# A change to a kernel

A Trainium2 kernel in Tile for eight cores. Each change is traced through the code before it is run; then its result is given, and at the end why.

## The inputs

From the reference program:

~~~python
D_MODEL = 1024
BATCH = 1
SEQ = 2048
DEPTH = 1
MEM_LEN = 256
GLA_HEADS = 4
GLA_DK = D_MODEL // 16
GLA_DV = D_MODEL // 8
GLA_KW = GLA_HEADS * GLA_DK
GLA_WIDTH = GLA_HEADS * GLA_DV
GLA_GATE_RANK = 16
GLA_TAU = 16.0
GLA_CHUNK = 64
CONV_CH = D_MODEL // 4
CONV_WIDTH = 3
XA_HEADS = 4
XA_DH = D_MODEL // 16
XA_WIDTH = XA_HEADS * XA_DH
MIX_WIDTH = GLA_WIDTH + CONV_CH + XA_WIDTH
IN_SIZES = (GLA_KW, GLA_KW, GLA_WIDTH, GLA_WIDTH, GLA_GATE_RANK,
            CONV_CH, CONV_CH, CONV_CH, XA_WIDTH)
IN_COLS = sum(IN_SIZES)
D_FF = 4 * D_MODEL
LN_EPS = 1e-5
RMS_EPS = 1e-6
kernel_name = "hybrid_gla_shortconv_memxattn_deepnorm"
_drawn_inputs = setup_float32
def setup_float32(seed: int = 0) -> dict:
    key = jax.random.key(0)
    ks = jax.random.split(key, 20)
    f32 = jnp.float32
    beta = (8.0 * DEPTH) ** -0.25
    def nrm(k, shape, scale):
        return jax.random.normal(k, shape, f32) * scale
    L = DEPTH
    return {
        "x": jax.random.normal(ks[0], (BATCH, SEQ, D_MODEL), f32),
        "mem": jax.random.normal(ks[1], (BATCH, MEM_LEN, D_MODEL), f32),
        "w_in": nrm(ks[2], (L, D_MODEL, IN_COLS), D_MODEL ** -0.5),
        "w_gate_up": nrm(ks[3], (L, GLA_GATE_RANK, GLA_KW), GLA_GATE_RANK ** -0.5),
        "b_gate": nrm(ks[4], (L, GLA_KW), 0.1),
        "conv_w": nrm(ks[5], (L, CONV_WIDTH, CONV_CH), CONV_WIDTH ** -0.5),
        "gla_norm_g": 1.0 + nrm(ks[6], (L, GLA_DV), 0.02),
        "w_mem_kv": nrm(ks[7], (L, D_MODEL, 2 * XA_WIDTH), D_MODEL ** -0.5),
        "w_out": nrm(ks[8], (L, MIX_WIDTH, D_MODEL), beta * MIX_WIDTH ** -0.5),
        "ln1_g": 1.0 + nrm(ks[9], (L, D_MODEL), 0.02),
        "ln1_b": nrm(ks[10], (L, D_MODEL), 0.02),
        "w_ff1": nrm(ks[11], (L, D_MODEL, D_FF), D_MODEL ** -0.5),
        "w_ff2": nrm(ks[12], (L, D_FF, D_MODEL), beta * D_FF ** -0.5),
        "ln2_g": 1.0 + nrm(ks[13], (L, D_MODEL), 0.02),
        "ln2_b": nrm(ks[14], (L, D_MODEL), 0.02),
    }
def setup_float32(seed=0):
    import zlib
    import numpy as np
    out = dict(_drawn_inputs(seed))
    spreads = {}
    factors = {'b_gate': 6.1,
     'gla_norm_g': 22.899,
     'ln1_g': 2.734,
     'ln1_b': 2.766,
     'ln2_g': 7.522,
     'ln2_b': 7.883,
     'mem': 3.957,
     'w_mem_kv': 3.886}
    for name, (base, spread) in spreads.items():
        noise = np.random.default_rng([zlib.crc32(name.encode()), seed]).standard_normal(out[name].shape)
        drawn = base * np.exp(spread * noise) if base else spread * noise
        out[name] = __import__('jax').numpy.asarray(drawn.astype(out[name].dtype))
    for name, factor in factors.items():
        out[name] = (out[name] * factor).astype(out[name].dtype)
    return out
def setup_inputs():
    return {k: jnp.asarray(v).astype(jnp.bfloat16) for k, v in setup_float32(0).items()}
~~~

## The kernel

This version passes the check below. Lines that stand in the diff are not repeated here, as marked.

~~~python
# ... lines 1 to 8 stand in the diff
AX = mybir.AxisListType
R = 8
ALPHA = 2.0 ** 0.25
LN_EPS = 1e-5
RMS_EPS = 1e-6
BIG = 1e30
ALL = ("core_a", "core_b", "hbm")
Q0, K0, V0, G0, A0, CB0, CC0, CH0, XQ0 = 0, 256, 512, 1024, 1536, 1552, 1808, 2064, 2320
PAY_A, PAY_H, PAY_KV, PAY = 256, 260, 264, 392
def input_shard_spec():
    return {"x": (None, ALL, None), "w_mem_kv": (None, None, ALL)}
def rank_table():
    t = np.zeros((R, 80), np.float32)
    for r in range(R):
# ... lines 23 to 29 stand in the diff
    nc = tc.nc
    groups = [list(range(R))]
    x = ins["x"][0]
    mem = ins["mem"][0]
    w_in, w_gate, b_gate = ins["w_in"][0], ins["w_gate_up"][0], ins["b_gate"]
    conv_w, gla_g, w_kv = ins["conv_w"][0], ins["gla_norm_g"], ins["w_mem_kv"][0]
# ... lines 36 to 56 stand in the diff
        vecs = keep.tile([128, 25], F32, name="vecs")
        xs = keep.tile([128, 2, 1024], BF16, name="xs")
# ... lines 59 to 66 stand in the diff
            mems = p1.tile([128, 2, 1024], BF16, name="mems")
# ... lines 68 to 121 stand in the diff
                    T.transpose(b[:, k * 128:(k + 1) * 128], src[:, t, k * 128:(k + 1) * 128], ident[:])
                for h in range(2):
                    (V.tensor_copy if (h + eng) % 2 == 0 else S.copy)(
                        out=dst[:, h * 4:h * 4 + 4, t * 128:(t + 1) * 128],
# ... lines 126 to 165 stand in the diff
                for k in range(8):
# ... lines 167 to 191 stand in the diff
            for t in range(2):
                for hp in range(2):
# ... lines 194 to 199 stand in the diff
                    T.matmul(bu[:, hp * 256:(hp + 1) * 256], lhsT=kut[:, t, hp, :], rhs=vt[:, t, hp * 256:(hp + 1) * 256],
                             start=(t == 0), stop=(t == 1))
            bur = bu[:].rearrange("p (h c) -> p h c", h=2)
# ... lines 203 to 245 stand in the diff
                    for i in range(4):
# ... lines 247 to 253 stand in the diff
                                 start=True, stop=True)
                        if i >= 2:
# ... lines 256 to 282 stand in the diff
            for hp in range(2):
                for mt in range(2):
                    T.transpose(bt[:, (hp * 2 + mt) * 128:(hp * 2 + mt + 1) * 128],
                                mkc[:, mt, 2 * hp:2 * hp + 2, :].rearrange("p h d -> p (h d)"), ident[:])
            btv = bt[:, 0:512].rearrange("p (h m) -> p h m", h=2)
            V.tensor_copy(out=mkpad[0:64, :, 0, :], in_=btv[0:64])
            S.copy(out=mkpad[64:128, :, 1, :], in_=btv[64:128])
            recv = rec[:, 4:8, PAY_KV:PAY].rearrange("p h (m d) -> p m h d", m=2)
            for par in range(2):
                for mt in range(2):
                    G.tensor_copy(out=mvpad[:, mt, par::2, par * 64:(par + 1) * 64], in_=recv[:, mt, par::2, :])
            recA = p1.tile([128, 8, 2], F32, name="recA")
            V.tensor_tensor(out=recA[:], in0=rec[:, :, PAY_A:PAY_A + 2], in1=rec[:, :, PAY_A + 2:PAY_A + 4], op=ALU.add)
            tmp = p1.tile([128, 2, 8, 8], F32, name="tmp")
            tabM = tab[:, 0:64].rearrange("p (j i) -> p j i", j=8)
            Lw = p1.tile([128, 2, 8], F32, name="Lw")
            for hp in range(2):
# ... lines 300 to 327 stand in the diff
                for hp in range(2):
                    b = bank()
                    T.matmul(b[:], lhsT=xq[:, hp, t * 128:(t + 1) * 128], rhs=mkpad[:, hp].rearrange("p a m -> p (a m)"),
                             start=True, stop=True)
                    V.tensor_reduce(out=nm[:, t, 2 * hp:2 * hp + 2], in_=b[:].rearrange("p (a m) -> p a m", a=2), axis=AX.X, op=ALU.max)
                    V.tensor_scalar(out=nm[:, t, 2 * hp:2 * hp + 2], in0=nm[:, t, 2 * hp:2 * hp + 2], scalar1=-0.125, scalar2=None, op0=ALU.mult)
                    for a in range(2):
                        h = 2 * hp + a
                        S.activation(out=pr[:, t, h], in_=b[:, a * 256:(a + 1) * 256], func=ACT.Exp, scale=0.125,
                                     bias=nm[:, t, h:h + 1], accum_out=ss[:, t, h:h + 1])
# ... lines 338 to 350 stand in the diff
                for a in range(2):
                    for mt in range(2):
# ... lines 353 to 378 stand in the diff
            for h in range(8):
                nc.sync.dma_start(out=wf2[h][:], in_=wf2r[:, h * 4:(h + 1) * 4, :])
            for i, n in enumerate(("ln1_g", "ln1_b", "ln2_g", "ln2_b")):
                nc.sync.dma_start(out=lnb[:, i, :], in_=ins[n][:, :].to_broadcast([128, 1024]))
            rr = p2.tile([128, 2, 1024], F32, name="rr")
# ... lines 384 to 420 stand in the diff
                        cc_ = c4 * 4 + c
                        for k in range(8):
                            T.matmul(b[:, c * 128:(c + 1) * 128], lhsT=wf1[:, k, cc_ * 128:(cc_ + 1) * 128],
                                     rhs=x1T[:, k, t * 128:(t + 1) * 128], start=(k == 0), stop=(k == 7))
                    hr = p2.tile([128, 512], BF16, name="hr", bufs=2)
# ... lines 426 to 448 stand in the diff
~~~

## The check

Each version is built for the chip and then run in the instruction-level simulator with its race detector on. The run must end, and the outputs must be finite and agree with the reference within bounds. A version can fail by a data race, a semaphore race, a deadlock, NaN or inf, wrong values, a read of memory that it has not written, or a refusal by the build. The simulator fills memory that was never written with NaN and refuses most reads of bytes that still belong to an earlier tile. Tile gives a tile its slot at its first write; tiles of one tag take their slots in the order in which the code first writes them, while other ready work may be reordered; a deadlock over slots is found when the kernel is built.

## Change 1, to the kernel above

~~~diff
--- before.py
+++ after.py
@@ -1,8 +1,10 @@
 import numpy as np
 from concourse import bass, mybir
 from concourse import tile
+from concourse.replica_groups import get_cc_xor_peer_info
 F32 = mybir.dt.float32
 BF16 = mybir.dt.bfloat16
+I8 = mybir.dt.int8
 U8 = mybir.dt.uint8
 ACT = mybir.ActivationFunctionType
 ALU = mybir.AluOpType
@@ -23,7 +25,7 @@
         for j in range(R):
             for i in range(R):
                 t[r, j * R + i] = 1.0 if j < i < r else 0.0
-            t[r, 64 + j] = 0.0 if j < r else -1e30
+            t[r, 64 + j] = 0.0 if j < r else 1e30
             t[r, 72 + j] = 1.0 if j == r - 1 else 0.0
     return t
 def kernel(tc: tile.TileContext, ins: dict, outs: list) -> None:
@@ -36,21 +38,14 @@
     w_out, w_ff1, w_ff2 = ins["w_out"][0], ins["w_ff1"][0], ins["w_ff2"][0]
     out = outs[0][0]
     table = nc.inline_tensor(rank_table())
-    eye = nc.inline_tensor(np.eye(128, dtype=np.float32))
-    tri = np.zeros((128, 2, 64), np.float32)
-    for s in range(128):
-        for b in range(2):
-            for t in range(64):
-                tri[s, b, t] = 1.0 if s <= b * 64 + t else 0.0
-    tri_d = nc.inline_tensor(tri.reshape(128, 128))
     V, S, G, T = nc.vector, nc.scalar, nc.gpsimd, nc.tensor
     with (
         tc.sbuf_pool(name="keep", bufs=1) as keep,
         tc.psum_pool(name="ps", bufs=8) as ps,
+        tc.manual_schedule(engines={mybir.EngineType.PE}),
     ):
         def bank(dt=F32):
             return ps.tile([128, 512 if dt == F32 else 1024], dt, name="bank", tag="bank")
-        pid = nc.partition_id()
         wo = keep.tile([128, 8, 1024], BF16, name="wo")
         wf1 = keep.tile([128, 8, 4096], BF16, name="wf1")
         ident = keep.tile([128, 128], BF16, name="ident")
@@ -59,8 +54,6 @@
         yT = keep.tile([128, 8, 256], BF16, name="yT")
         epsl = keep.tile([128, 1], F32, name="epsl")
         epsr = keep.tile([128, 1], F32, name="epsr")
-        V.memset(epsl[:], LN_EPS)
-        V.memset(epsr[:], RMS_EPS)
         with tc.sbuf_pool(name="ph1", bufs=1) as p1:
             win = p1.tile([128, 8, 2576], BF16, name="win")
             xT = p1.tile([128, 8, 256], BF16, name="xT")
@@ -68,54 +61,69 @@
             memT = p1.tile([128, 8, 256], BF16, name="memT")
             wkv = p1.tile([128, 8, 64], BF16, name="wkv")
             wg = p1.tile([128, 256], BF16, name="wg")
+            aT = p1.tile([128, 256], BF16, name="aT")
             vraw = p1.tile([128, 128], BF16, name="vraw")
             tab = p1.tile([128, 80], F32, name="tab")
-            mask = p1.tile([128, 128], U8, name="mask")
+            mask = p1.tile([128, 128], I8, name="mask")
             onesd = p1.tile([128, 128], BF16, name="onesd")
             ones = p1.tile([128, 256], F32, name="ones")
+            V.memset(wg[:], 0.0)
+            V.memset(aT[:], 0.0)
+            V.memset(aT[32:33, :], 1.0)
+            V.memset(vraw[:], 0.0)
+            G.memset(ident[:], 1.0)
+            G.affine_select(out=ident[:], in_=ident[:], compare_op=ALU.is_equal, fill=0.0, base=0,
+                            pattern=[[-1, 128]], channel_multiplier=1)
             xr = x.rearrange("(t p) d -> p t d", p=128)
             nc.sync.dma_start(out=xs[:, 0, :], in_=xr[:, 0, :])
             nc.scalar.dma_start(out=xs[:, 1, :], in_=xr[:, 1, :])
+            nc.scalar.dma_start(out=wg[0:16, :], in_=w_gate[:, :])
+            nc.scalar.dma_start(out=wg[32:33, :], in_=b_gate[:, :])
             wir = w_in.rearrange("(k p) c -> p k c", p=128)
             def load_w(c0, c1):
                 nc.sync.dma_start(out=win[:, :, c0:c1], in_=wir[:, :, c0:c1])
             load_w(A0, CC0)
             load_w(K0, V0)
-            load_w(V0, G0)
-            load_w(CC0, XQ0)
-            load_w(Q0, K0)
+            load_w(V0, V0 + 256)
+            load_w(V0 + 256, G0)
             nc.sync.dma_start(out=mems[:], in_=mem.rearrange("(t p) d -> p t d", p=128))
             nc.sync.dma_start(out=wkv[:], in_=w_kv.rearrange("(k p) c -> p k c", p=128))
-            load_w(G0, A0)
+            load_w(CC0, CH0)
+            load_w(CH0, XQ0)
+            load_w(Q0, K0)
             load_w(XQ0, 2576)
+            load_w(G0, G0 + 256)
+            load_w(G0 + 256, A0)
             wor = w_out.rearrange("(k p) c -> p k c", p=128)
-            for h in range(2):
-                nc.sync.dma_start(out=wo[:, :, h * 512:(h + 1) * 512], in_=wor[:, :, h * 512:(h + 1) * 512])
+            for h in range(4):
+                nc.sync.dma_start(out=wo[:, :, h * 256:(h + 1) * 256], in_=wor[:, :, h * 256:(h + 1) * 256])
             wf1r = w_ff1.rearrange("(k p) c -> p k c", p=128)
-            for h in range(8):
-                nc.sync.dma_start(out=wf1[:, :, h * 512:(h + 1) * 512], in_=wf1r[:, :, h * 512:(h + 1) * 512])
+            for h in range(16):
+                nc.sync.dma_start(out=wf1[:, :, h * 256:(h + 1) * 256], in_=wf1r[:, :, h * 256:(h + 1) * 256])
             wf2r = w_ff2.rearrange("(k p) c -> p k c", p=128)
-            G.dma_start(out=ident[:], in_=eye[:, :])
-            V.memset(vraw[:], 0.0)
-            V.memset(wg[:], 0.0)
-            G.dma_start(out=wg[0:16, :], in_=w_gate[:, :])
+            pid = nc.gpsimd.partition_id()
             G.dma_start(out=vraw[0:8, :], in_=ins["ln1_g"][:, :].rearrange("o (k p) -> (o k) p", p=128))
             G.dma_start(out=vraw[8:16, :], in_=ins["ln1_b"][:, :].rearrange("o (k p) -> (o k) p", p=128))
-            G.dma_start(out=vraw[16:18, :], in_=b_gate.rearrange("o (k p) -> (o k) p", p=128))
-            G.dma_start(out=vraw[18:24, :], in_=conv_w.rearrange("w (k p) -> (w k) p", p=128))
-            G.dma_start(out=vraw[24:25, :], in_=gla_g[:, :])
-            G.dma_start(out=mask[:], in_=tri_d[:, :])
+            G.dma_start(out=vraw[16:22, :], in_=conv_w.rearrange("w (k p) -> (w k) p", p=128))
+            G.dma_start(out=vraw[22:23, :], in_=gla_g[:, :])
             G.dma_start(out=tab[:], in_=table[bass.ds(pid, 1), :].to_broadcast([128, 80]))
             V.memset(onesd[:], 1.0 / 128)
             V.memset(ones[:], 1.0)
+            V.memset(epsl[:], LN_EPS)
+            V.memset(epsr[:], RMS_EPS)
             qpad = p1.tile([128, 2, 4, 2, 64], BF16, name="qpad")
             qipad = p1.tile([128, 2, 2, 256], BF16, name="qipad")
             mkpad = p1.tile([128, 2, 2, 256], BF16, name="mkpad")
             mvpad = p1.tile([128, 2, 4, 128], BF16, name="mvpad")
             sc0 = p1.tile([128, 4, 4, 64], BF16, name="sc0")
             sc1 = p1.tile([128, 4, 2, 64], BF16, name="sc1")
-            for t_ in (qpad, qipad, mkpad, mvpad, sc0, sc1):
+            u = p1.tile([128, 2, 258], BF16, name="u")
+            V.memset(u[:, :, 0:2], 0.0)
+            for t_ in (qpad, qipad, sc0, sc1, mkpad, mvpad):
                 G.memset(t_[:], 0.0)
+            G.memset(mask[:], 1.0)
+            G.affine_select(out=mask[:], in_=mask[:], compare_op=ALU.is_ge, fill=0.0, base=0,
+                            pattern=[[1, 128]], channel_multiplier=-1)
             def transpose_in(dst, src, t, eng):
                 b = bank(BF16)
                 for k in range(8):
@@ -126,40 +134,38 @@
                         in_=b[:, h * 512:(h + 1) * 512].rearrange("p (k c) -> p k c", k=4))
             transpose_in(xT, xs, 0, 0)
             transpose_in(xT, xs, 1, 0)
-            bv = bank(BF16)
-            T.transpose(bv[:, 0:128], vraw[:], ident[:])
-            V.tensor_copy(out=vecs[:], in_=bv[:, 0:25])
-            g1v, b1v, bgv, cwv, gnv = (vecs[:, 0:8], vecs[:, 8:16], vecs[:, 16:18], vecs[:, 18:24], vecs[:, 24:25])
             def zt(b, j, c0):
                 for k in range(8):
                     T.matmul(b[:, j * 256:(j + 1) * 256], lhsT=win[:, k, c0:c0 + 128], rhs=xT[:, k, :],
                              start=(k == 0), stop=(k == 7))
-            aT = p1.tile([128, 256], BF16, name="aT")
             ba = bank()
             zt(ba, 0, A0)
-            V.tensor_copy(out=aT[:], in_=ba[:, 0:256])
+            V.tensor_copy(out=aT[0:32, :], in_=ba[0:32, 0:256])
             kT = p1.tile([128, 2, 256], BF16, name="kT")
             bk = bank()
             zt(bk, 0, K0)
-            zt(bk, 1, K0 + 128)
             bg = bank()
             for hp in range(2):
                 T.matmul(bg[:, hp * 256:(hp + 1) * 256], lhsT=wg[:, hp * 128:(hp + 1) * 128], rhs=aT[:],
                          start=True, stop=True)
-            ab = p1.tile([128, 2, 256], F32, name="ab")
-            mn = p1.tile([128, 2, 256], F32, name="mn")
-            for hp in range(2):
-                S.activation(out=ab[:, hp, :], in_=bg[:, hp * 256:(hp + 1) * 256], func=ACT.Abs, bias=bgv[:, hp:hp + 1])
-                V.tensor_scalar(out=mn[:, hp, :], in0=bg[:, hp * 256:(hp + 1) * 256], scalar1=bgv[:, hp:hp + 1],
-                                scalar2=0.0, op0=ALU.add, op1=ALU.min)
-            S.activation(out=ab[:], in_=ab[:], func=ACT.Exp, scale=-1.0)
-            S.activation(out=ab[:], in_=ab[:], func=ACT.Ln, bias=1.0)
-            V.tensor_tensor(out=mn[:], in0=mn[:], in1=ab[:], op=ALU.subtract)
-            Bc = p1.tile([128, 2, 256], F32, name="Bc")
-            for hp in range(2):
-                V.tensor_tensor_scan(out=Bc[:, hp, :], data0=ones[:], data1=mn[:, hp, :], initial=0.0,
+            zt(bk, 1, K0 + 128)
+            sp = p1.tile([128, 2, 256], F32, name="sp")
+            S.activation(out=sp[:].rearrange("p h t -> p (h t)"), in_=bg[:], func=ACT.Softplus, scale=-1.0)
+            NB = p1.tile([128, 2, 256], F32, name="NB")
+            for hp in range(2):
+                V.tensor_tensor_scan(out=NB[:, hp, :], data0=ones[:], data1=sp[:, hp, :], initial=0.0,
                                      op0=ALU.mult, op1=ALU.add)
             S.copy(out=kT[:].rearrange("p h t -> p (h t)"), in_=bk[:])
+            pay = p1.tile([128, PAY], BF16, name="pay")
+            bend = p1.tile([128, 2], F32, name="bend")
+            V.tensor_scalar(out=bend[:], in0=NB[:, :, 255], scalar1=-1.0 / 16, scalar2=None, op0=ALU.mult)
+            V.tensor_copy(out=pay[:, PAY_A:PAY_A + 2], in_=NB[:, :, 255])
+            V.tensor_tensor(out=pay[:, PAY_A + 2:PAY_A + 4], in0=NB[:, :, 255], in1=pay[:, PAY_A:PAY_A + 2], op=ALU.subtract)
+            ku = sp
+            kub = p1.tile([128, 2, 256], BF16, name="kub")
+            for hp in range(2):
+                S.activation(out=ku[:, hp, :], in_=NB[:, hp, :], func=ACT.Exp, scale=1.0 / 16, bias=bend[:, hp:hp + 1])
+                V.tensor_tensor(out=kub[:, hp], in0=ku[:, hp], in1=kT[:, hp], op=ALU.mult)
             vt = p1.tile([128, 2, 512], BF16, name="vt")
             for t in range(2):
                 b = bank()
@@ -167,25 +173,28 @@
                     T.matmul(b[:], lhsT=xT[:, k, t * 128:(t + 1) * 128], rhs=win[:, k, V0:V0 + 512],
                              start=(k == 0), stop=(k == 7))
                 S.copy(out=vt[:, t, :], in_=b[:])
-            pay = p1.tile([128, PAY], BF16, name="pay")
-            bend = p1.tile([128, 2], F32, name="bend")
-            V.tensor_scalar(out=bend[:], in0=Bc[:, :, 255], scalar1=1.0 / 16, scalar2=None, op0=ALU.mult)
-            V.tensor_copy(out=pay[:, PAY_A:PAY_A + 2], in_=Bc[:, :, 255])
-            V.tensor_tensor(out=pay[:, PAY_A + 2:PAY_A + 4], in0=Bc[:, :, 255], in1=pay[:, PAY_A:PAY_A + 2], op=ALU.subtract)
-            ku = p1.tile([128, 2, 256], F32, name="ku")
-            kub = p1.tile([128, 2, 256], BF16, name="kub")
-            for hp in range(2):
-                S.activation(out=ku[:, hp, :], in_=Bc[:, hp, :], func=ACT.Exp, scale=-1.0 / 16, bias=bend[:, hp:hp + 1])
-            V.tensor_tensor(out=kub[:], in0=ku[:], in1=kT[:], op=ALU.mult)
+            transpose_in(memT, mems, 0, 0)
+            transpose_in(memT, mems, 1, 1)
+            bv = bank(BF16)
+            T.transpose(bv[:, 0:128], vraw[:], ident[:])
+            V.tensor_copy(out=vecs[:, 0:23], in_=bv[:, 0:23])
+            g1v, b1v, cwv = vecs[:, 0:8], vecs[:, 8:16], vecs[:, 16:22]
+            gnv = vecs[:, 23:24]
+            V.tensor_scalar(out=gnv, in0=vecs[:, 22:23], scalar1=0.5, scalar2=None, op0=ALU.mult)
             cc = p1.tile([128, 2, 256], BF16, name="cc")
             bcc = bank()
             zt(bcc, 0, CC0)
             zt(bcc, 1, CC0 + 128)
             S.copy(out=cc[:].rearrange("p h t -> p (h t)"), in_=bcc[:])
+            bm = bank()
+            for mt in range(2):
+                for k in range(8):
+                    T.matmul(bm[:, mt * 64:(mt + 1) * 64], lhsT=memT[:, k, mt * 128:(mt + 1) * 128], rhs=wkv[:, k, :],
+                             start=(k == 0), stop=(k == 7))
+            V.tensor_copy(out=pay[:, PAY_KV:PAY], in_=bm[:, 0:128])
             bch = bank()
             zt(bch, 0, CH0)
             zt(bch, 1, CH0 + 128)
-            u = p1.tile([128, 2, 258], BF16, name="u")
             V.tensor_tensor(out=u[:, :, 2:258], in0=bch[:].rearrange("p (h t) -> p h t", h=2), in1=cc[:], op=ALU.mult)
             V.tensor_copy(out=pay[:, PAY_H:PAY_H + 4].rearrange("p (c t) -> p c t", c=2), in_=u[:, :, 256:258])
             bt = bank(BF16)
@@ -194,6 +203,8 @@
                     T.transpose(bt[:, (t * 2 + hp) * 128:(t * 2 + hp + 1) * 128], kub[:, hp, t * 128:(t + 1) * 128], ident[:])
             kut = p1.tile([128, 2, 2, 128], BF16, name="kut")
             S.copy(out=kut[:].rearrange("p t h d -> p (t h d)"), in_=bt[:, 0:512])
+            bq = bank()
+            zt(bq, 0, Q0)
             bu = bank()
             for hp in range(2):
                 for t in range(2):
@@ -203,43 +214,54 @@
             payu = pay[:, 0:256].rearrange("p (h c) -> p h c", h=2)
             V.tensor_copy(out=payu[0:64], in_=bur[0:64, :, 0:128])
             S.copy(out=payu[64:128], in_=bur[64:128, :, 128:256])
-            transpose_in(memT, mems, 0, 0)
-            transpose_in(memT, mems, 1, 1)
-            bm = bank()
-            for mt in range(2):
-                for k in range(8):
-                    T.matmul(bm[:, mt * 64:(mt + 1) * 64], lhsT=memT[:, k, mt * 128:(mt + 1) * 128], rhs=wkv[:, k, :],
-                             start=(k == 0), stop=(k == 7))
-            V.tensor_copy(out=pay[:, PAY_KV:PAY], in_=bm[:, 0:128])
             rec = p1.tile([128, R, PAY], BF16, name="rec")
             with tc.collective(replica_groups=groups, shared_outs=[rec[:]], sems=1) as ccx:
                 (rs,) = ccx.sems
                 inc = ccx.remote_dma_broadcast_einops(rec[:], pay[:], remote_sem=rs, repeat="R p f -> S p R f")
                 ccx.wait_inc(rs, inc, acquire=[rec[:]])
+            cv = p1.tile([128, 2, 256], BF16, name="cv")
+            for c in range(2):
+                V.tensor_scalar(out=cv[:, c], in0=u[:, c, 0:256], scalar1=cwv[:, c:c + 1], scalar2=None, op0=ALU.mult)
+                for w in range(1, 3):
+                    V.scalar_tensor_tensor(out=cv[:, c], in0=u[:, c, w:w + 256], scalar=cwv[:, 2 * w + c:2 * w + c + 1], in1=cv[:, c],
+                                           op0=ALU.mult, op1=ALU.add)
             qT = p1.tile([128, 2, 256], BF16, name="qT")
-            bq = bank()
-            zt(bq, 0, Q0)
             zt(bq, 1, Q0 + 128)
             S.mul(out=qT[:].rearrange("p h t -> p (h t)"), in_=bq[:], mul=0.125)
-            Bmid = Bc[:].rearrange("p h (b t) -> p h b t", b=4)[:, :, :, 31]
+            xq = p1.tile([128, 2, 256], BF16, name="xq")
+            b = bank()
+            zt(b, 0, XQ0)
+            zt(b, 1, XQ0 + 128)
+            S.copy(out=xq[:].rearrange("p h t -> p (h t)"), in_=b[:])
+            sg = p1.tile([128, 4, 256], BF16, name="sg")
+            th = p1.tile([128, 2, 512], BF16, name="th")
+            def gate_half(h2):
+                b = bank()
+                zt(b, 0, G0 + h2 * 256)
+                zt(b, 1, G0 + h2 * 256 + 128)
+                S.activation(out=th[:, h2], in_=b[:], func=ACT.Tanh, scale=0.5)
+                V.scalar_tensor_tensor(out=sg[:, h2 * 2:h2 * 2 + 2, :].rearrange("p h t -> p (h t)"), in0=th[:, h2], scalar=1.0,
+                                       in1=b[:], op0=ALU.add, op1=ALU.mult)
+            gate_half(0)
+            Nmid = NB[:].rearrange("p h (b t) -> p h b t", b=4)[:, :, :, 31]
             mref = p1.tile([128, 2, 4], F32, name="mref")
-            V.tensor_scalar(out=mref[:], in0=Bmid, scalar1=1.0 / 16, scalar2=None, op0=ALU.mult)
+            V.tensor_scalar(out=mref[:], in0=Nmid, scalar1=-1.0 / 16, scalar2=None, op0=ALU.mult)
             dq = p1.tile([128, 2, 4, 64], F32, name="dq")
             for hp in range(2):
-                V.tensor_tensor(out=dq[:, hp], in0=Bc[:, hp, :].rearrange("p (b t) -> p b t", b=4),
-                                in1=Bmid[:, hp, :].unsqueeze(2).to_broadcast([128, 4, 64]), op=ALU.subtract)
-            S.activation(out=dq[:], in_=dq[:], func=ACT.Exp, scale=1.0 / 16)
+                V.tensor_tensor(out=dq[:, hp], in0=NB[:, hp, :].rearrange("p (b t) -> p b t", b=4),
+                                in1=Nmid[:, hp, :].unsqueeze(2).to_broadcast([128, 4, 64]), op=ALU.subtract)
+            S.activation(out=dq[:], in_=dq[:], func=ACT.Exp, scale=-1.0 / 16)
             ei = p1.tile([128, 2, 256], BF16, name="ei")
-            S.activation(out=ei[:], in_=Bc[:], func=ACT.Exp, scale=1.0 / 16)
+            S.activation(out=ei[:], in_=NB[:], func=ACT.Exp, scale=-1.0 / 16)
             for par in range(2):
                 sl = slice(par * 64, par * 64 + 64)
                 for hp in range(2):
                     V.scalar_tensor_tensor(out=qpad[sl, hp, :, par, :], in0=dq[sl, hp], scalar=BIG,
                                            in1=qT[sl, hp, :].rearrange("p (b t) -> p b t", b=4), op0=ALU.min, op1=ALU.mult)
-                V.tensor_tensor(out=qipad[sl, :, par, :], in0=ei[sl], in1=qT[sl], op=ALU.mult)
+                G.tensor_tensor(out=qipad[sl, :, par, :], in0=ei[sl], in1=qT[sl], op=ALU.mult)
             sc0v = sc0[:].rearrange("p (a h) b t -> p a b h t", h=2)
             sc1v = sc1[:].rearrange("p (a h) b t -> p a b h t", h=2)
-            with tc.sbuf_pool(name="kh", bufs=2) as khp:
+            with tc.sbuf_pool(name="kh", bufs=4) as khp:
                 for hp in range(2):
                     b0 = bank()
                     b1 = bank()
@@ -247,7 +269,7 @@
                         n = 128 if i < 2 else 256
                         ek = khp.tile([128, 256], F32, name="ek")
                         kh = khp.tile([128, 256], BF16, name="kh")
-                        S.activation(out=ek[:, 0:n], in_=Bc[:, hp, 0:n], func=ACT.Exp, scale=-1.0 / 16, bias=mref[:, hp, i:i + 1])
+                        S.activation(out=ek[:, 0:n], in_=NB[:, hp, 0:n], func=ACT.Exp, scale=1.0 / 16, bias=mref[:, hp, i:i + 1])
                         V.scalar_tensor_tensor(out=kh[:, 0:n], in0=ek[:, 0:n], scalar=BIG, in1=kT[:, hp, 0:n],
                                                op0=ALU.min, op1=ALU.mult)
                         T.matmul(b0[:, i * 128:(i + 1) * 128], lhsT=kh[:, 0:128], rhs=qpad[:, hp, i].rearrange("p h t -> p (h t)"),
@@ -256,27 +278,10 @@
                             T.matmul(b1[:, (i - 2) * 128:(i - 1) * 128], lhsT=kh[:, 128:256],
                                      rhs=qpad[:, hp, i].rearrange("p h t -> p (h t)"), start=True, stop=True)
                     for i in range(2):
-                        mk = mask[:, i * 64:(i + 1) * 64].unsqueeze(1).to_broadcast([128, 2, 64])
+                        mk = mask[:, i * 64:(i + 1) * 64].bitcast(U8).unsqueeze(1).to_broadcast([128, 2, 64])
                         V.copy_predicated(out=sc0v[:, hp, i], mask=mk, data=b0[:, i * 128:(i + 1) * 128].rearrange("p (h t) -> p h t", h=2))
                         V.copy_predicated(out=sc1v[:, hp, i], mask=mk, data=b1[:, i * 128:(i + 1) * 128].rearrange("p (h t) -> p h t", h=2))
                     S.copy(out=sc0v[:, hp, 2:4], in_=b0[:, 256:512].rearrange("p (b h t) -> p b h t", b=2, h=2))
-            sg = p1.tile([128, 4, 256], BF16, name="sg")
-            for h2 in range(2):
-                b = bank()
-                zt(b, 0, G0 + h2 * 256)
-                zt(b, 1, G0 + h2 * 256 + 128)
-                S.activation(out=sg[:, h2 * 2:h2 * 2 + 2, :].rearrange("p h t -> p (h t)"), in_=b[:], func=ACT.Silu)
-            V.tensor_scalar(out=sg[:], in0=sg[:], scalar1=gnv, scalar2=None, op0=ALU.mult)
-            cb = p1.tile([128, 2, 256], BF16, name="cb")
-            b = bank()
-            zt(b, 0, CB0)
-            zt(b, 1, CB0 + 128)
-            S.copy(out=cb[:].rearrange("p h t -> p (h t)"), in_=b[:])
-            xq = p1.tile([128, 2, 256], BF16, name="xq")
-            b = bank()
-            zt(b, 0, XQ0)
-            zt(b, 1, XQ0 + 128)
-            S.copy(out=xq[:].rearrange("p h t -> p (h t)"), in_=b[:])
             mkc = p1.tile([128, 2, 4, 64], BF16, name="mkc")
             V.tensor_copy(out=mkc[:], in_=rec[:, 0:4, PAY_KV:PAY].rearrange("p h (m d) -> p m h d", m=2))
             bt = bank(BF16)
@@ -300,28 +305,13 @@
                 V.tensor_tensor(out=tmp[:, hp], in0=tabM, in1=recA[:, :, hp].unsqueeze(1).to_broadcast([128, 8, 8]), op=ALU.mult)
             V.tensor_reduce(out=Lw[:], in_=tmp[:], axis=AX.X, op=ALU.add)
             V.tensor_tensor(out=Lw[:], in0=Lw[:], in1=tab[:, 64:72].unsqueeze(1).to_broadcast([128, 2, 8]), op=ALU.add)
-            S.activation(out=Lw[:], in_=Lw[:], func=ACT.Exp, scale=1.0 / 16)
-            Sf = p1.tile([128, 2, 128], F32, name="Sf")
+            S.activation(out=Lw[:], in_=Lw[:], func=ACT.Exp, scale=-1.0 / 16)
             Sb = p1.tile([128, 2, 128], BF16, name="Sb")
-            for hp in range(2):
-                V.tensor_scalar(out=Sf[:, hp], in0=rec[:, 0, hp * 128:(hp + 1) * 128], scalar1=Lw[:, hp, 0:1], scalar2=None, op0=ALU.mult)
-                for j in range(1, 7):
-                    V.scalar_tensor_tensor(out=(Sb if j == 6 else Sf)[:, hp], in0=rec[:, j, hp * 128:(hp + 1) * 128],
-                                           scalar=Lw[:, hp, j:j + 1], in1=Sf[:, hp], op0=ALU.mult, op1=ALU.add)
-            ht = p1.tile([128, 4, 8], F32, name="ht")
-            hs = p1.tile([128, 4], F32, name="hs")
-            V.tensor_tensor(out=ht[:], in0=rec[:, :, PAY_H:PAY_H + 4].rearrange("p r c -> p c r"),
-                            in1=tab[:, 72:80].unsqueeze(1).to_broadcast([128, 4, 8]), op=ALU.mult)
-            V.tensor_reduce(out=hs[:], in_=ht[:], axis=AX.X, op=ALU.add)
-            V.tensor_copy(out=u[:, :, 0:2], in_=hs[:].rearrange("p (c t) -> p c t", c=2))
-            cv = p1.tile([128, 2, 256], BF16, name="cv")
-            for c in range(2):
-                V.tensor_scalar(out=cv[:, c], in0=u[:, c, 0:256], scalar1=cwv[:, c:c + 1], scalar2=None, op0=ALU.mult)
-                for w in range(1, 3):
-                    V.scalar_tensor_tensor(out=cv[:, c], in0=u[:, c, w:w + 256], scalar=cwv[:, 2 * w + c:2 * w + c + 1], in1=cv[:, c],
-                                           op0=ALU.mult, op1=ALU.add)
-            V.tensor_tensor(out=yT[:, 4:6, :], in0=cv[:], in1=cb[:], op=ALU.mult)
-            pr = p1.tile([128, 2, 4, 256], BF16, name="pr")
+            dg = p1.tile([128, 2, 7, 128], BF16, name="dg")
+            for hp, E in ((0, V), (1, G)):
+                for j in range(7):
+                    E.tensor_scalar(out=dg[:, hp, j], in0=ident[:], scalar1=Lw[:, hp, j:j + 1], scalar2=None, op0=ALU.mult)
+            pr = mems[:].rearrange("p t (h m) -> p t h m", h=4)
             nm = p1.tile([128, 2, 4], F32, name="nm")
             ss = p1.tile([128, 2, 4], F32, name="ss")
             for t in range(2):
@@ -338,13 +328,52 @@
                 V.reciprocal(out=ss[:, t], in_=ss[:, t])
                 for h in range(4):
                     V.tensor_scalar(out=pr[:, t, h], in0=pr[:, t, h], scalar1=ss[:, t, h:h + 1], scalar2=None, op0=ALU.mult)
-            pT = p1.tile([128, 4, 2, 256], BF16, name="pT")
+            gate_half(1)
+            cb = p1.tile([128, 2, 256], BF16, name="cb")
+            b = bank()
+            zt(b, 0, CB0)
+            zt(b, 1, CB0 + 128)
+            S.copy(out=cb[:].rearrange("p h t -> p (h t)"), in_=b[:])
+            ht = p1.tile([128, 4, 8], F32, name="ht")
+            hs = p1.tile([128, 4], F32, name="hs")
+            V.tensor_tensor(out=ht[:], in0=rec[:, :, PAY_H:PAY_H + 4].rearrange("p r c -> p c r"),
+                            in1=tab[:, 72:80].unsqueeze(1).to_broadcast([128, 4, 8]), op=ALU.mult)
+            V.tensor_reduce(out=hs[:], in_=ht[:], axis=AX.X, op=ALU.add)
+            for c in range(2):
+                V.scalar_tensor_tensor(out=cv[:, c, 0:2], in0=hs[:, 2 * c:2 * c + 2], scalar=cwv[:, c:c + 1], in1=cv[:, c, 0:2],
+                                       op0=ALU.mult, op1=ALU.add)
+                V.scalar_tensor_tensor(out=cv[:, c, 0:1], in0=hs[:, 2 * c + 1:2 * c + 2], scalar=cwv[:, 2 + c:3 + c], in1=cv[:, c, 0:1],
+                                       op0=ALU.mult, op1=ALU.add)
+            V.tensor_tensor(out=yT[:, 4:6, :], in0=cv[:], in1=cb[:], op=ALU.mult)
+            b = bank()
+            for hp in range(2):
+                for j in range(7):
+                    T.matmul(b[:, hp * 128:(hp + 1) * 128], lhsT=dg[:, hp, j], rhs=rec[:, j, hp * 128:(hp + 1) * 128],
+                             start=(j == 0), stop=(j == 6))
+            V.tensor_copy(out=Sb[:].rearrange("p h c -> p (h c)"), in_=b[:, 0:256])
+            ob_ = [bank(), bank()]
+            for hp in range(2):
+                for a in range(2):
+                    h = 2 * hp + a
+                    o = ob_[hp][:, a * 256:(a + 1) * 256]
+                    T.matmul(o, lhsT=vt[:, 0, h * 128:(h + 1) * 128], rhs=sc0[:, h].rearrange("p b t -> p (b t)"), start=True, stop=False)
+                    T.matmul(o[:, 128:256], lhsT=vt[:, 1, h * 128:(h + 1) * 128], rhs=sc1[:, h].rearrange("p b t -> p (b t)"),
+                             start=False, stop=False)
+                    T.matmul(o, lhsT=Sb[:, hp], rhs=qipad[:, hp, a], start=False, stop=True)
+            sq = p1.tile([128, 2, 512], BF16, name="sq")
+            rt = p1.tile([128, 2, 512], F32, name="rt")
+            for hp in range(2):
+                S.activation(out=sq[:, hp], in_=ob_[hp][:], func=ACT.Square)
+            pT = memT[:].rearrange("p (h m) t -> p h m t", h=4)
             for h in range(4):
                 b = bank(BF16)
                 for mt in range(2):
                     for t in range(2):
                         T.transpose(b[:, (mt * 2 + t) * 128:(mt * 2 + t + 1) * 128], pr[:, t, h, mt * 128:(mt + 1) * 128], ident[:])
                 (V.tensor_copy if h % 2 else S.copy)(out=pT[:, h].rearrange("p m t -> p (m t)"), in_=b[:, 0:512])
+            bss = [bank(), bank()]
+            for hp in range(2):
+                T.matmul(bss[hp][:], lhsT=onesd[:], rhs=sq[:, hp], start=True, stop=True)
             b = bank()
             for hp in range(2):
                 n = 0
@@ -353,26 +382,14 @@
                         T.matmul(b[:, hp * 256:(hp + 1) * 256], lhsT=mvpad[:, mt, 2 * hp + a, :], rhs=pT[:, 2 * hp + a, mt, :],
                                  start=(n == 0), stop=(n == 3))
                         n += 1
+            for hp in range(2):
+                S.activation(out=rt[:, hp], in_=bss[hp][:], func=ACT.Sqrt, bias=epsr[:])
+                V.reciprocal(out=rt[:, hp], in_=rt[:, hp])
+                yv = yT[:, 2 * hp:2 * hp + 2, :].rearrange("p h t -> p (h t)")
+                V.tensor_tensor(out=sq[:, hp], in0=ob_[hp][:], in1=rt[:, hp], op=ALU.mult)
+                V.scalar_tensor_tensor(out=yv, in0=sq[:, hp], scalar=gnv, in1=sg[:, 2 * hp:2 * hp + 2].rearrange("p h t -> p (h t)"),
+                                       op0=ALU.mult, op1=ALU.mult)
             S.copy(out=yT[:, 6:8, :].rearrange("p h t -> p (h t)"), in_=b[:])
-            sq = p1.tile([128, 2, 512], BF16, name="sq")
-            rt = p1.tile([128, 2, 512], F32, name="rt")
-            for hp in range(2):
-                b = bank()
-                for a in range(2):
-                    h = 2 * hp + a
-                    o = b[:, a * 256:(a + 1) * 256]
-                    T.matmul(o, lhsT=vt[:, 0, h * 128:(h + 1) * 128], rhs=sc0[:, h].rearrange("p b t -> p (b t)"), start=True, stop=False)
-                    T.matmul(o[:, 128:256], lhsT=vt[:, 1, h * 128:(h + 1) * 128], rhs=sc1[:, h].rearrange("p b t -> p (b t)"),
-                             start=False, stop=False)
-                    T.matmul(o, lhsT=Sb[:, hp], rhs=qipad[:, hp, a], start=False, stop=True)
-                S.activation(out=sq[:, hp], in_=b[:], func=ACT.Square)
-                bs = bank()
-                T.matmul(bs[:], lhsT=onesd[:], rhs=sq[:, hp], start=True, stop=True)
-                S.activation(out=rt[:, hp], in_=bs[:], func=ACT.Ln, bias=epsr[:])
-                S.activation(out=rt[:, hp], in_=rt[:, hp], func=ACT.Exp, scale=-0.5)
-                yv = yT[:, 2 * hp:2 * hp + 2, :].rearrange("p h t -> p (h t)")
-                V.tensor_tensor(out=sq[:, hp], in0=b[:], in1=rt[:, hp], op=ALU.mult)
-                V.tensor_tensor(out=yv, in0=sq[:, hp], in1=sg[:, 2 * hp:2 * hp + 2].rearrange("p h t -> p (h t)"), op=ALU.mult)
         with tc.sbuf_pool(name="ph2", bufs=1, reuse_waits="tile") as p2:
             wf2 = [p2.tile([128, 4, 1024], BF16, name=f"wf2_{h}") for h in range(8)]
             lnb = p2.tile([128, 4, 1024], BF16, name="lnb")
@@ -384,37 +401,44 @@
             z = p2.tile([128, 2, 1024], BF16, name="z")
             x1T = p2.tile([128, 8, 256], BF16, name="x1T")
             hT = p2.tile([128, 32, 256], BF16, name="hT")
-            st = p2.tile([128, 4, 2, 6], F32, name="st")
+            st = p2.tile([128, 4, 4, 6], F32, name="st")
             mv = p2.tile([128, 4, 2], F32, name="mv")
             rs_ = p2.tile([128, 4], F32, name="rs_")
             ob = p2.tile([128, 2, 1024], BF16, name="ob")
-            def ln_stats(i, t):
-                V.bn_aggr(out=mv[:, i], in_=st[:, i].rearrange("p a b -> p (a b)"))
-                S.activation(out=rs_[:, i:i + 1], in_=mv[:, i, 1:2], func=ACT.Ln, bias=epsl[:])
-                S.activation(out=rs_[:, i:i + 1], in_=rs_[:, i:i + 1], func=ACT.Exp, scale=-0.5)
-            for t in range(2):
+            def ln_stats(i, n):
+                V.bn_aggr(out=mv[:, i], in_=st[:, i, 0:n].rearrange("p a b -> p (a b)"))
+                S.activation(out=rs_[:, i:i + 1], in_=mv[:, i, 1:2], func=ACT.Sqrt, bias=epsl[:])
+                V.reciprocal(out=rs_[:, i:i + 1], in_=rs_[:, i:i + 1])
+            bo = [[bank(), bank()], [bank(), bank()]]
+            def wo_part(t, ks, first, last):
                 for n in range(2):
-                    b = bank()
-                    for k in range(8):
-                        T.matmul(b[:], lhsT=yT[:, k, t * 128:(t + 1) * 128], rhs=wo[:, k, n * 512:(n + 1) * 512],
-                                 start=(k == 0), stop=(k == 7))
+                    for k in ks:
+                        T.matmul(bo[t][n][:], lhsT=yT[:, k, t * 128:(t + 1) * 128], rhs=wo[:, k, n * 512:(n + 1) * 512],
+                                 start=(first and k == ks[0]), stop=(last and k == ks[-1]))
+            def ln1(t):
+                for n in range(2):
                     sl = slice(n * 512, (n + 1) * 512)
-                    V.scalar_tensor_tensor(out=rr[:, t, sl], in0=xs[:, t, sl], scalar=ALPHA, in1=b[:], op0=ALU.mult, op1=ALU.add)
+                    V.scalar_tensor_tensor(out=rr[:, t, sl], in0=xs[:, t, sl], scalar=ALPHA, in1=bo[t][n][:], op0=ALU.mult, op1=ALU.add)
                     V.bn_stats(out=st[:, t, n], in_=rr[:, t, sl])
-                ln_stats(t, t)
-                V.tensor_scalar(out=z[:, t], in0=rr[:, t], scalar1=mv[:, t, 0:1], scalar2=rs_[:, t:t + 1], op0=ALU.subtract, op1=ALU.mult)
-                b = bank(BF16)
-                for k in range(8):
-                    T.transpose(b[:, k * 128:(k + 1) * 128], z[:, t, k * 128:(k + 1) * 128], ident[:])
-                for k in range(8):
-                    o, i_ = x1T[:, k, t * 128:(t + 1) * 128], b[:, k * 128:(k + 1) * 128]
-                    if k % 2 == 0:
-                        V.tensor_scalar(out=o, in0=i_, scalar1=g1v[:, k:k + 1], scalar2=b1v[:, k:k + 1], op0=ALU.mult, op1=ALU.add)
-                    else:
-                        S.activation(out=o, in_=i_, func=ACT.Identity, scale=g1v[:, k:k + 1], bias=b1v[:, k:k + 1])
-                V.tensor_tensor(out=z[:, t], in0=z[:, t], in1=lnb[:, 0], op=ALU.mult)
-                V.tensor_tensor(out=z[:, t], in0=z[:, t], in1=lnb[:, 1], op=ALU.add)
-            for t in range(2):
+                ln_stats(t, 2)
+                for n in range(2):
+                    sl = slice(n * 512, (n + 1) * 512)
+                    V.tensor_scalar(out=z[:, t, sl], in0=rr[:, t, sl], scalar1=mv[:, t, 0:1], scalar2=rs_[:, t:t + 1], op0=ALU.subtract, op1=ALU.mult)
+            def x1_transpose(t):
+                for hf in range(2):
+                    b = bank(BF16)
+                    for k in range(4 * hf, 4 * hf + 4):
+                        T.transpose(b[:, (k % 4) * 128:(k % 4 + 1) * 128], z[:, t, k * 128:(k + 1) * 128], ident[:])
+                    for k in range(4 * hf, 4 * hf + 4):
+                        o, i_ = x1T[:, k, t * 128:(t + 1) * 128], b[:, (k % 4) * 128:(k % 4 + 1) * 128]
+                        if k % 2 == 0:
+                            V.tensor_scalar(out=o, in0=i_, scalar1=g1v[:, k:k + 1], scalar2=b1v[:, k:k + 1], op0=ALU.mult, op1=ALU.add)
+                        else:
+                            S.activation(out=o, in_=i_, func=ACT.Identity, scale=g1v[:, k:k + 1], bias=b1v[:, k:k + 1])
+            def x1_rows(t):
+                G.tensor_tensor(out=z[:, t], in0=z[:, t], in1=lnb[:, 0], op=ALU.mult)
+                G.tensor_tensor(out=z[:, t], in0=z[:, t], in1=lnb[:, 1], op=ALU.add)
+            def ff1(t):
                 for c4 in range(8):
                     b = bank()
                     for c in range(4):
@@ -426,23 +450,59 @@
                     S.activation(out=hr[:], in_=b[:], func=ACT.Relu)
                     V.tensor_tensor(out=hT[:, c4 * 4:c4 * 4 + 4, t * 128:(t + 1) * 128], in0=hr[:].rearrange("p (c t) -> p c t", c=4),
                                     in1=hr[:].rearrange("p (c t) -> p c t", c=4), op=ALU.mult)
-            allo = [nc.dram_tensor(f"allo{t}", [R, 128, 1024], BF16) for t in range(2)]
+            wo_part(0, (4, 5), True, False)
+            wo_part(1, (4, 5), True, False)
+            wo_part(0, (6, 7), False, False)
+            wo_part(0, (0, 1, 2, 3), False, True)
+            ln1(0)
+            wo_part(1, (6, 7), False, False)
+            wo_part(1, (0, 1, 2, 3), False, True)
+            x1_transpose(0)
+            x1_rows(0)
+            ln1(1)
+            ff1(0)
+            x1_transpose(1)
+            x1_rows(1)
+            ff1(1)
+            slots = wf1[:].rearrange("p a b -> p (a b)").rearrange("p (t c r f) -> p t c r f", t=4, c=2, r=8)[:, 0:2]
+            outv = out.rearrange("(r t p) (c f) -> t c p r f", r=R, t=2, c=2)
+            def gather_out(t):
+                with tc.collective(replica_groups=groups, shared_outs=[wf1[:]], sems=2) as ccx:
+                    for arm in tc.SwitchCoreId([mybir.EngineType.Pool, mybir.EngineType.SP], n=512):
+                        lg = arm.logical
+                        rank = lg % R
+                        if rank == 0:
+                            ccx.wait_entry_barrier(synchronizes=[wf1[:]])
+                            inc = sum(bin(get_cc_xor_peer_info(lg + r, r, node_id_4=arm.node_id_4).peer_dma_mask).count("1")
+                                      for r in range(1, R))
+                            for c in range(2):
+                                nc.sync.dma_start(out=outv[t, c, :, 0, :], in_=ob[:, t, c * 512:(c + 1) * 512])
+                            for c in range(2):
+                                ccx.wait_inc(ccx.sems[c], inc, acquire=[slots[:, t, c, 1:8, :]])
+                                nc.sync.dma_start(out=outv[t, c, :, 1:8, :], in_=slots[:, t, c, 1:8, :])
+                        else:
+                            peer = get_cc_xor_peer_info(lg, rank, node_id_4=arm.node_id_4)
+                            for c in range(2):
+                                ccx.remote_dma(slots[:, t, c, rank, :], ob[:, t, c * 512:(c + 1) * 512], remote_sem=ccx.sems[c],
+                                               pid=peer.peer_pid, routing_id=peer.peer_routing_id, dma_engine_mask=peer.peer_dma_mask)
             for t in range(2):
-                for n in range(2):
+                g = 0
+                for n0, n1 in ((0, 512), (512, 1024)) if t == 0 else ((0, 512), (512, 768), (768, 1024)):
                     b = bank()
                     for k in range(32):
                         w = wf2[k // 4][:, k % 4]
-                        T.matmul(b[:], lhsT=hT[:, k, t * 128:(t + 1) * 128], rhs=w[:, n * 512:(n + 1) * 512],
+                        T.matmul(b[:, 0:n1 - n0], lhsT=hT[:, k, t * 128:(t + 1) * 128], rhs=w[:, n0:n1],
                                  start=(k == 0), stop=(k == 31))
-                    sl = slice(n * 512, (n + 1) * 512)
-                    V.scalar_tensor_tensor(out=rr[:, t, sl], in0=z[:, t, sl], scalar=ALPHA, in1=b[:], op0=ALU.mult, op1=ALU.add)
-                    V.bn_stats(out=st[:, 2 + t, n], in_=rr[:, t, sl])
-                ln_stats(2 + t, t)
-                V.scalar_tensor_tensor(out=rr[:, t], in0=rr[:, t], scalar=mv[:, 2 + t, 0:1], in1=lnb[:, 2], op0=ALU.subtract, op1=ALU.mult)
-                V.scalar_tensor_tensor(out=ob[:, t], in0=rr[:, t], scalar=rs_[:, 2 + t:3 + t], in1=lnb[:, 3], op0=ALU.mult, op1=ALU.add)
-                dst = allo[t]
-                with tc.collective(replica_groups=groups, shared_outs=[dst[:, :, :]], sems=1) as ccx:
-                    (rs,) = ccx.sems
-                    inc = ccx.remote_dma_broadcast_einops(dst[:, :, :].rearrange("r p f -> p r f"), ob[:, t], remote_sem=rs, repeat="R p f -> S p R f")
-                    ccx.wait_inc(rs, inc, acquire=[dst[:, :, :]])
-                nc.sync.dma_start(out=out.rearrange("(r t p) d -> t r p d", r=R, t=2)[t], in_=dst[:, :, :])
+                    sl = slice(n0, n1)
+                    V.scalar_tensor_tensor(out=rr[:, t, sl], in0=z[:, t, sl], scalar=ALPHA, in1=b[:, 0:n1 - n0], op0=ALU.mult, op1=ALU.add)
+                    for c0 in range(n0, n1, 256):
+                        V.bn_stats(out=st[:, 2 + t, g], in_=rr[:, t, c0:c0 + 256])
+                        g += 1
+                ln_stats(2 + t, 4)
+                for c in range(2):
+                    sl = slice(c * 512, (c + 1) * 512)
+                    V.tensor_scalar(out=z[:, t, sl], in0=rr[:, t, sl], scalar1=mv[:, 2 + t, 0:1], scalar2=rs_[:, 2 + t:3 + t],
+                                    op0=ALU.subtract, op1=ALU.mult)
+                    V.tensor_tensor(out=z[:, t, sl], in0=z[:, t, sl], in1=lnb[:, 2, sl], op=ALU.mult)
+                    V.tensor_tensor(out=ob[:, t, sl], in0=z[:, t, sl], in1=lnb[:, 3, sl], op=ALU.add)
+                gather_out(t)
~~~

### Trace

1. The diff, in order.
 - Imports, `I8`, and the sign of the `1e30` entries in `table`.
 - `eye` and `tri_d` go. `manual_schedule` covers PE.
 - The eps memsets move. `ident` and `mask` (now I8) are built by memset and `affine_select`. `wg` row 32 takes `b_gate`; `aT` gets a ones row.
 - Weight loads are split. `vraw` drops to 23 rows. `u` gets a zero halo.
 - Gate: `ab/mn/Bc` become `sp/NB`, with `ku = sp`.
 - memT, `bm`, `bq` half 0, `xq`, `cv` and `gate_half` move.
 - `kh` bufs go 2 to 4. `Sf` becomes `dg` plus matmuls. `pr` and `pT` alias `mems` and `memT`.
 - The GLA output uses `ob_`, `bss`, Sqrt and reciprocal.
 - Phase 2: four `bo` banks, `st` with 4 groups, `x1_rows` on G, slots inside `wf1`, `gather_out`.

2. Gate product. `zt(ba, 0, A0)` covers columns 1536..1663, and `load_w(A0, CC0)` loads 1536..1807. `aT[0:32]` takes rows 0..31 of `ba`. Rows 16..31 hold conv columns, but `wg` is zero there. Row 32 is ones times `b_gate`, and the rest is memset, so `bg` = a·W + b, all of it written.

3. Do the signs agree everywhere? `sp` = softplus(-g) = -log sigmoid(g), so `NB` is the old `Bc` negated.
 - `bend` = -NB255/16, and `ku` = exp((NB_t - NB255)/16), at most 1 as before.
 - `dq` uses scale -1/16. `mref` is -Nmid/16 with `ek` at scale +1/16. `ei` uses -1/16.
 - `recA` sums are negated; `Lw` adds +1e30 for j >= r and takes exp with -1/16, which is zero.
 All match. `ku = sp` overwrites `sp` after both scans read it; this is one tile, so the dependency is tracked. Whether the simulator evaluates Softplus accurately the Trainium skill does not say.

4. Constants. `ident` keeps 1 where p - i = 0. `mask` keeps 1 where i - p >= 0, the old `s <= b * 64 + t`. The value 1 in I8 has the same byte under `bitcast(U8)`. `vraw` rows 16..21 are conv_w and row 22 is gla_g; `cwv` is 16:22, and `gnv` is column 23, written as half of column 22 before any read. `vecs` has 25 columns.

5. SiLU. `(tanh(x/2)+1)*x` is twice silu, and the 0.5 in `gnv` cancels it in the last multiply of `yv`. `scalar_tensor_tensor` has `b` as its only PSUM tensor and `th` in SBUF, within the limit the Trainium skill gives on its PSUM page of one PSUM tensor input per VectorE instruction.

6. Convolution fix. With zeros at u[0:2], t = 0 lacks u[-2]w0 + u[-1]w1 and t = 1 lacks u[-1]w0. For c = 1, `hs[:, 2:4]` times `cwv[:, 1:2]` goes to cv[0:2], then `hs[:, 3:4]` times `cwv[:, 3:4]` goes to cv[0]. That is exactly the missing part. The sent halo, u[256:258], is t = 254 and 255.

7. State sum. The `dg` diagonals times `rec[:, j, ...]` for j = 0..6 rebuild the weighted sum. j = 7 has no weight in any rank. hp = 0 completes before hp = 1 starts in the same bank, so the second start clears bits of a finished group only. G touches SBUF alone for `dg` and `qipad`.

8. Could split groups lose partial sums? `bk` and `bq` finish half 0 before half 1 starts. In `wo_part`, bank bo[0][0] gets start at k = 4 only; k = 5, 6, 7, 0..2 accumulate, and k = 3 stops. Each `bo` owns a whole bank, so other groups' starts clear other banks. In `ob_`, start is set on the full 256-column write, and the a = 1 group begins after a = 0 ended.

9. Does fixed PE order exhaust 8 banks? `bq` stays live over `bu` and is then finished by its own second half. The score loop holds b0 and b1. At the output: `ob_` 2, transposes in flight, `bss` 2 and `b` 1. Four transposes could fill the rest, but V and S free them into `pT` without later PE work. `bss` is freed by Sqrt and `ob_` by the product with `rt`, whose matmuls precede. `bo` holds 4; `x1_transpose(0)` needs `ln1(0)`, whose banks closed earlier in PE order. FF1 uses one bank at a time, freed by Relu. No bank waits on a later PE instruction.

10. Aliases. `mems` is 2x1024 = (h 4, m 256), and its old readers are the memT transposes. `memT` is 8x256 = (4,2,256), and its old reader is `bm`. Both are the same tiles, so write-after-read order is tracked. Space falls: about 17 KiB leaves `ph1` against about 12.5 KiB added. `st` adds 192 B.

11. Phase 2 values. For t = 1 the blocks are 0..512, 512..768 and 768..1024, so g = 0,1 then 2 then 3: four 256-wide groups, and `ln_stats(2 + t, 4)` reads four. LN1 writes and reads two. `x1_rows` changes `z` in place after the transposes read it. The final `z` reuse follows the `rr` read; bf16 rounding adds little.

12. Is gathering into `wf1` safe? `wf1` holds 32768 elements per partition; 4·2·8·512 is 32768, and slots use the first half. `ff1(1)` is the last reader and is written before both gathers. A remote write must not reach core 0 before its `ff1(1)` ends. `shared_outs=[wf1[:]]` declares the target, and rank 0, which sends nothing, calls `wait_entry_barrier(synchronizes=[wf1[:]])`. Senders show no such call; whether `remote_dma` waits inside is not in the printed lines.

13. Counts and targets. Rank 3 uses peer 3 xor 3 = 0 and slot 3; rank 7 uses slot 7. `inc` sums mask bits for r = 1..7, one semaphore per c, so the c = 1 increments cannot satisfy the c = 0 wait. The DMA page of the Trainium skill warns against in-flight transfers sharing a semaphore and taking partial counts; here seven share each, but the wait asks for the full total. Gather 1 writes slots t = 1, disjoint from t = 0. Slot 0 is unused, since `ob` goes out directly.

14. Only rank 0 writes `out`, over r 0 and 1..7, both t and both c: all 2048 rows. Whether the other cores' `out` is compared is not printed.

15. Every value path balances and no bank cycle appears. The riskiest access is the remote write into `slots[:, t, c, rank, :]`, held by `shared_outs=[wf1[:]]` with the entry barrier. Remaining doubts are that barrier on the sender side and the output of ranks 1..7. The forecast is a pass.

Verdict before the run: it passes the check (chance of passing: 73 in 100).

### Result

The version failed with a semaphore race.

~~~text
concourse.bass_interp.WorkerRaceCondition: Worker process crashed during simulation: 1 (exit code 1), 2 (exit code 1), 4 (exit code 1), 6 (exit code 1), 8 (exit code 1)
Worker 1 raised bass_rust.SemaphoreRace: core 7 (I-2976) increments semaphore 255:monotonic_255 from 32 to 34 and is ordered neither after Pool (I-1525)'s wait for it >= 32 nor after core 0 (I-1514) (incremented it to 18), core 7 (I-1514) (incremented it to 20), core 1 (I-1514) (incremented it to 22), core 5 (I-1514) (incremented it to 24), core 3 (I-1514) (incremented it to 26), core 4 (I-1514) (incremented it to 28), core 2 (I-1514) (incremented it to 30), core 6 (I-1514) (incremented it to 32), which that wait counted: on hardware it may land first and be what that wait saw instead.
(The other workers' errors are in this exception's `raised`, and on stderr.)
~~~

## Trying a fix

Core 7's I-2976 raises monotonic_255 from 32 to 34, unordered against Pool I-1525's wait for 32 and the eight I-1514 increments, 18 to 32. Eight increments of 2 make 16 per collective, so the likely sequence is: `rec` to 16, entry to `gather_out(0)` to 32, core 7's entry to `gather_out(1)` next. The old all-to-all broadcast made each core receive from every other core, after that core's entry wait. The changed gather sends only to rank 0; core 7 receives nothing that proves the waiting core passed its wait, yet enters again. A repair can be an answer from the waiting core or no second entry. One collective for both `t` supplies the latter without an extra message; each `c` semaphore then awaits `2 * inc` for both halves.

~~~diff
--- before.py
+++ after.py
@@ -467,5 +467,5 @@
             slots = wf1[:].rearrange("p a b -> p (a b)").rearrange("p (t c r f) -> p t c r f", t=4, c=2, r=8)[:, 0:2]
             outv = out.rearrange("(r t p) (c f) -> t c p r f", r=R, t=2, c=2)
-            def gather_out(t):
+            def gather_out():
                 with tc.collective(replica_groups=groups, shared_outs=[wf1[:]], sems=2) as ccx:
                     for arm in tc.SwitchCoreId([mybir.EngineType.Pool, mybir.EngineType.SP], n=512):
@@ -476,14 +476,17 @@
                             inc = sum(bin(get_cc_xor_peer_info(lg + r, r, node_id_4=arm.node_id_4).peer_dma_mask).count("1")
                                       for r in range(1, R))
+                            for t in range(2):
+                                for c in range(2):
+                                    nc.sync.dma_start(out=outv[t, c, :, 0, :], in_=ob[:, t, c * 512:(c + 1) * 512])
                             for c in range(2):
-                                nc.sync.dma_start(out=outv[t, c, :, 0, :], in_=ob[:, t, c * 512:(c + 1) * 512])
-                            for c in range(2):
-                                ccx.wait_inc(ccx.sems[c], inc, acquire=[slots[:, t, c, 1:8, :]])
-                                nc.sync.dma_start(out=outv[t, c, :, 1:8, :], in_=slots[:, t, c, 1:8, :])
+                                ccx.wait_inc(ccx.sems[c], 2 * inc, acquire=[slots[:, 0, c, 1:8, :], slots[:, 1, c, 1:8, :]])
+                                for t in range(2):
+                                    nc.sync.dma_start(out=outv[t, c, :, 1:8, :], in_=slots[:, t, c, 1:8, :])
                         else:
                             peer = get_cc_xor_peer_info(lg, rank, node_id_4=arm.node_id_4)
-                            for c in range(2):
-                                ccx.remote_dma(slots[:, t, c, rank, :], ob[:, t, c * 512:(c + 1) * 512], remote_sem=ccx.sems[c],
-                                               pid=peer.peer_pid, routing_id=peer.peer_routing_id, dma_engine_mask=peer.peer_dma_mask)
+                            for t in range(2):
+                                for c in range(2):
+                                    ccx.remote_dma(slots[:, t, c, rank, :], ob[:, t, c * 512:(c + 1) * 512], remote_sem=ccx.sems[c],
+                                                   pid=peer.peer_pid, routing_id=peer.peer_routing_id, dma_engine_mask=peer.peer_dma_mask)
             for t in range(2):
                 g = 0
@@ -506,3 +509,3 @@
                     V.tensor_tensor(out=z[:, t, sl], in0=z[:, t, sl], in1=lnb[:, 2, sl], op=ALU.mult)
                     V.tensor_tensor(out=ob[:, t, sl], in0=z[:, t, sl], in1=lnb[:, 3, sl], op=ALU.add)
-                gather_out(t)
+            gather_out()
~~~

Only one entry follows `rec`, whose all-to-all data orders it, so no increment beyond 32 remains from a second gather. Each sender adds its mask count twice to each `c` semaphore, matching `2 * inc`; all four slot blocks are disjoint, and no memory is added. The risk is a fault hidden so far, in the one-way data signals or in the values, or a build refusal over two acquired slices. A pass is likely. Chance of passing: 80 in 100.

The patched version passed the check.

The pass confirms that one collective, with `2 * inc` per `c` semaphore, clears the race and hides no second fault that the check finds; the patched version was not run on a chip. It cures the fault. It gives up the first gather's overlap with the `t = 1` work, and core 0's copies for a `c` await both halves. "or no second entry" omits a third repair: ordering the entry after the counted increments.

## Why change 1 failed

An increment must be ordered after the earlier wait, or after the increments that wait counted; the message states this rule. The `rec` broadcast protected the round before. In the starting kernel the output broadcasts too went to every core, and that kernel passes the check.

The message says the increment may land first on hardware; no printed line shows that happening. The detector reports an unordered remote increment whichever way it lands, so only the checker is shown to object.

The trace in hindsight. Steps 12 and 13 fell short, and step 15 concluded too much from them. Step 12 asked only whether a remote write could hit `wf1` early, and left the sender's wait open. Step 13 counted the data semaphores, "one semaphore per c", and never the ready signals of successive collectives. Step 15 then took "`shared_outs=[wf1[:]]` with the entry barrier" as the closing line, without asking what orders one entry barrier before the next.

The printed code raised the question: `gather_out(t)` runs twice, opens its collective inside, and gives ranks 1 to 7 nothing to receive, whereas the replaced `remote_dma_broadcast_einops` delivered to all. The patched version keeps the one-way gather and passes with a single entry.

The wait that step 13 counts on belongs to the later read of `slots`: by default `ccx.wait_inc` only declares a count, and later accesses to `acquire` wait for it. What the step says of the totals stands.

To carry over. When an all-to-all exchange becomes a gather to one core, or any exchange in which some core no longer hears from every other, and another collective over the same cores follows, check what orders each sender's next ready signal after every other core's previous entry wait, or after the signals that wait counted, apart from checking the data semaphores.
